# A change to a kernel

A Trainium2 kernel in raw Bass. Each change is traced through the code before it is run; then its result is given, and at the end why.

## The inputs

From the reference program:

~~~python
D_MODEL = 2048
BATCH = 1
SEQ = 256
DEPTH = 1
DEC_BATCH = 8
DEC_SEQ = 16
PAST_LEN = 256
CHUNK = 64
N_HEADS = 16
HEAD_DIM = 64
ATTN_W = N_HEADS * HEAD_DIM
POOL_WINDOWS = (2, 4, 8, 16)
POOL_GROUPS = 4
POOL_W = 1024
POOL_GW = POOL_W // POOL_GROUPS
POOL_OUT_GW = D_MODEL // POOL_GROUPS
POOL_HIST = 15
D_FF = 4 * D_MODEL
Q_BLOCK = 128
EPS = 1e-6
SCALE = HEAD_DIM ** -0.5
OFF_Q = 0
OFF_K = OFF_Q + ATTN_W
OFF_V = OFF_K + ATTN_W
OFF_F = OFF_V + ATTN_W
OFF_U = OFF_F + N_HEADS
OFF_GA = OFF_U + POOL_W
OFF_GB = OFF_GA + D_MODEL
IN_W = OFF_GB + D_MODEL
kernel_name = "fox_pool_gated_streaming_encoder"
_drawn_inputs = setup_inputs
def setup_inputs(seed: int = 0) -> dict:
    key = jax.random.key(seed)
    ks = jax.random.split(key, 24)
    f32 = jnp.float32
    nrm = lambda k, s, sc: jax.random.normal(k, s, f32) * sc
    gain = lambda k: 1.0 + 0.1 * jax.random.normal(k, (DEPTH, D_MODEL), f32)
    return {
        "x_prompt": nrm(ks[0], (BATCH, SEQ, D_MODEL), 1.0),
        "x_sample": nrm(ks[1], (DEC_BATCH, DEC_SEQ, D_MODEL), 1.0),
        "cache_k": nrm(ks[2], (DEPTH, DEC_BATCH, PAST_LEN, N_HEADS, HEAD_DIM), 1.0),
        "cache_v": nrm(ks[3], (DEPTH, DEC_BATCH, PAST_LEN, N_HEADS, HEAD_DIM), 1.0),
        "cache_logf": jax.nn.log_sigmoid(3.0 + nrm(ks[4], (DEPTH, DEC_BATCH, PAST_LEN, N_HEADS), 1.0)),
        "state_pool": nrm(ks[5], (DEPTH, DEC_BATCH, POOL_HIST, POOL_W), 1.0),
        "g_mix_pre": gain(ks[6]),
        "w_in": nrm(ks[7], (DEPTH, D_MODEL, IN_W), D_MODEL ** -0.5),
        "b_f": 3.0 + nrm(ks[8], (DEPTH, N_HEADS), 0.1),
        "w_attn_up": nrm(ks[9], (DEPTH, ATTN_W, D_MODEL), ATTN_W ** -0.5),
        "w_pool": nrm(ks[10], (DEPTH, POOL_GROUPS, POOL_GW, POOL_OUT_GW), POOL_GW ** -0.5),
        "pool_scale": gain(ks[11]),
        "w_out": nrm(ks[12], (DEPTH, D_MODEL, D_MODEL), D_MODEL ** -0.5),
        "g_mix_post": gain(ks[13]),
        "g_ffn_pre": gain(ks[14]),
        "w_ff1": nrm(ks[15], (DEPTH, D_MODEL, D_FF), D_MODEL ** -0.5),
        "w_ff2": nrm(ks[16], (DEPTH, D_FF, D_MODEL), D_FF ** -0.5),
        "g_ffn_post": gain(ks[17]),
    }
def setup_inputs(seed=0):
    import zlib
    import numpy as np
    out = dict(_drawn_inputs(seed))
    spreads = {}
    factors = {}
    for name, (base, spread) in spreads.items():
        noise = np.random.default_rng([zlib.crc32(name.encode()), seed]).standard_normal(out[name].shape)
        drawn = base * np.exp(spread * noise) if base else spread * noise
        out[name] = __import__('jax').numpy.asarray(drawn.astype(out[name].dtype))
    for name, factor in factors.items():
        out[name] = (out[name] * factor).astype(out[name].dtype)
    return out
~~~

## The kernel

This version passes the check below. Parts that the changes do not touch are left out, as marked.

~~~python
from contextlib import ExitStack
import concourse.bass as bass
from concourse import mybir
F32 = mybir.dt.float32
F32R = mybir.dt.float32r
I32 = mybir.dt.int32
ALU = mybir.AluOpType
ACT = mybir.ActivationFunctionType
P = 128
D = 2048
KD = D // P
SEQ = 256
BD = 8
QS = 16
PAST = 256
T = SEQ + BD * QS
# ... lines 17 to 42 left out
BATCH_KEYS = PAST // P
SCOL = PAST + P
# ... lines 45 to 71 left out
Q_BANK = ({"Q1": 4, "C31": 5, "Q3": 6, "Q2": 7, "Q7": 2, "Q5": 3, "E": 0, "Q6": 1, "Q4": 4},
# ... lines 73 to 89 left out
def streaming_encoder(nc, x_prompt, x_sample, cache_k, cache_v, cache_logf, state_pool,
# ... lines 91 to 116 left out
    ncs_dram = nc.dram_tensor("ncs_dram", [PAIRS, BD, 2, SCOL], F32, kind="Internal").ap()
    BASE = (nc.sbuf_base + 63) // 64 * 64
    at = [0]
    def place(name, shape, dt, offset=None):
        size = 4
        for n in shape[1:]:
            size *= n
        if offset is None:
            offset = at[0]
        at[0] = (offset + size + 31) // 32 * 32
        return nc.alloc_sbuf_tensor_at(name, shape, dt, offset=BASE + offset)
# ... lines 128 to 146 left out
    u_new = place("u_new", [P, PC, BD * QS], F32, BRB + 6 * 1024)
# ... lines 148 to 163 left out
    clf = place("clf", [P, BATCH_KEYS, BD * H], F32)
    logf_all = place("logf_all", [P, PAST + QS], F32)
    ncs = place("ncs", [P, SCOL], F32)
    gain_nat = place("gain_nat", [KD, 3, P], F32)
    ones = place("ones", [P, PAST + QS], F32)
# ... lines 169 to 187 left out
    cnt_f = place("cnt_f", [P, HIST], F32)
    mask_t = place("mask_t", [P, 2, P], F32)
    mx = place("mx", [P, 6], F32)
    nmx = place("nmx", [P, 6], F32)
    esum = place("esum", [P, 6], F32)
    erec = place("erec", [P, 6], F32)
    R = (at[0] + 63) // 64 * 64
    LIMIT = nc.sbuf_usable_end - BASE
    x_sb = place("x_sb", [P, TT, D], F32, R)
    pl_hi = place("pl_hi", [P, PC, T], F32R, R)
    pl_lo = place("pl_lo", [P, PC, T], F32R)
    u_p = place("u_p", [P, PC, HIST + SEQ], F32)
    u_s = place("u_s", [P, PC, BD, HIST + QS], F32)
    win_p = place("win_p", [P, 2, 2, HIST + SEQ], F32)
    win_s = place("win_s", [P, 2, 2, BD, HIST + QS], F32)
    st_nat = place("st_nat", [BD * HIST, POOLW], F32)
    pooled = place("pooled", [P, 2, T], F32, at[0] - 4 * KB)
# ... lines 205 to 211 stand in the diff
    vt = place("vt", [P, T], F32)
    k_nat = place("k_nat", [P, TT, P], F32)
    v_nat = place("v_nat", [P, TT, P], F32)
    bias_p = place("bias_p", [P, 2, SEQ], F32)
    bias_0 = place("bias_0", [P, 2, P], F32)
    bias_s = place("bias_s", [P, 2, SCOL], F32)
    s_p = place("s_p", [P, 2, P + SEQ], F32)
    s_s = place("s_s", [P, 2, SCOL], F32)
    pt_p = place("pt_p", [P, 2, P + SEQ], F32)
    pt_s = place("pt_s", [P, 2, SCOL], F32)
    o_nat = place("o_nat", [P, 2, P], F32)
    assert at[0] <= LIMIT, (at[0], LIMIT)
    sg_a = place("sg_a", [P, 2, T], F32, R)
    sg_b = place("sg_b", [P, 2, T], F32)
    mt_hi = place("mt_hi", [P, KD, T], F32R, R + 8 * KB)
    mt_lo = place("mt_lo", [P, KD, T], F32R)
    sig_b = place("sig_b", [P, KD, T], F32, R + 8 * KB)
# ... lines 229 to 247 left out
    with ExitStack() as ctx:
        ps = ctx.enter_context(nc.psum_tensor("ps", [P, 8, 512], F32))
# ... lines 250 to 253 left out
        G = [0, 1]
        TP = [2, 3]
        S = [4, 5, 6, 7]
# ... lines 257 to 305 left out
        tp_free = sems("tp_free", 2)
        s_full = sems("s_full", 4)
# ... lines 308 to 310 left out
        max_ready = sem("max_ready")
# ... lines 312 to 318 left out
        a_hi_ready, a_lo_ready = sem("a_hi_ready"), sem("a_lo_ready")
# ... lines 320 to 382 left out
        def later(index):
            return not isinstance(index, int) or index > 0
        @block.sync
        def _(sp):
# ... lines 387 to 451 left out
            def load_x(c0, r, lap, src, k, w):
# ... lines 453 to 459 left out
                else:
                    sp.wait_ge(lo_ready, freed(c0, r - XRAWS) + lap * (3 * CONVS))
                    if later(lap):
# ... lines 463 to 500 left out
        def _(pe):
# ... lines 502 to 504 left out
            def across(n, more, bank, tiles, k0, nk, x_hi, x_lo, k_last, parts=(0, 1), banks=None):
                slot = unit(n, more)
                w = tiles * P
                if banks is None:
                    banks = [bank + c for c in range(tiles)]
# ... lines 510 to 512 left out
                for k in range(nk // 2 * parts[0], nk // 2 * (parts[-1] + 1)):
                    for c in range(tiles):
                        out = ps[:, banks[c], 0:T]
                        cols = slice(c * P, (c + 1) * P)
                        kk = k0 + k
                        pe.matmul(out, wh[:, k, cols], x_hi[:, kk, :], start=(kk == 0), stop=False)
                        pe.matmul(out, wh[:, k, cols], x_lo[:, kk, :], start=False, stop=False)
                        last = pe.matmul(out, wl[:, k, cols], x_hi[:, kk, :], start=False,
# ... lines 521 to 524 left out
            def down(n, more, banks, k0, x_hi, x_lo, k_last, ended, tiles=(0, 1, 2), uses=1, kept=None):
# ... lines 526 to 535 left out
                for t in tiles:
                    out = ps[:, banks[t], :]
                    rows = slice(t * P, (t + 1) * P)
# ... lines 539 to 569 left out
            for q in range(8):
# ... lines 571 to 579 left out
                if q == 6:
                    pe.wait_ge(ht_lo_ready, KD)
                    pe.wait_ge(state_landed, 16)
                    for n in range(2):
                        for c in range(4):
                            last = pe.transpose(ps[:, 1 + n, c * P:c * P + BD * HIST],
                                                st_nat[:, (4 * n + c) * P:(4 * n + c + 1) * P],
                                                ident[0:BD * HIST, 0:BD * HIST])
                        last.then_inc(aux_psum, 1)
                    pe.wait_ge(clf_landed, 32)
                    for t in range(BATCH_KEYS):
                        last = pe.transpose(ps[:, 0, t * P:(t + 1) * P], clf[:, t, :], ident[:, :])
                    pe.wait_ge(gains_landed, 48)
                    for n in range(1, 3):
                        last = pe.transpose(ps[:, 0, PAST + n * KD:PAST + (n + 1) * KD], gain_nat[:, n, :],
# ... lines 595 to 608 left out
            for s, g in enumerate(ORDER):
# ... lines 610 to 613 left out
                for j in range(4):
                    if s > 0:
                        pe.wait_ge([brb_act, brb_act, brb_dve, brb_dve][j], 2 * (s - 1) + 1 + j % 2)
                    for k in range(2):
                        cols = slice(j * P, (j + 1) * P)
                        kk = 2 * g + k
                        pe.matmul(ps[:, j, 0:T], wh[:, k, cols], pl_hi[:, kk, :], start=(k == 0), stop=False)
                        pe.matmul(ps[:, j, 0:T], wh[:, k, cols], pl_lo[:, kk, :], start=False, stop=False)
                        last = pe.matmul(ps[:, j, 0:T], wl[:, k, cols], pl_hi[:, kk, :], start=False,
# ... lines 623 to 642 left out
            def rows_back(a, par):
                pe.wait_ge(k_saved, a + 1)
                pe.wait_ge(v_saved, a + 1)
                for x, src in ((0, kt[par]), (1, vt)):
                    if later(a):
                        pe.wait_ge(tp_free[x], a * 5)
# ... lines 649 to 652 left out
            def scores_prompt(a, par):
                pe.wait_ge(q_saved, a + 1)
                if later(a):
                    pe.wait_ge(a_lo_ready, a * 2)
                for h in range(2):
                    last = pe.matmul(ps[:, S[0], h * P:(h + 1) * P], qp[par][:, h, 0:P], kt[par][:, 0:P],
                                     start=True, stop=True)
                last.then_inc(s_full[0], 1)
                if later(a):
                    pe.wait_ge(onat_ready, a)
                for h in range(2):
                    last = pe.matmul(ps[:, S[1], h * SEQ:(h + 1) * SEQ], qp[par][:, h, P:SEQ],
                                     kt[par][:, 0:SEQ], start=True, stop=True)
                last.then_inc(s_full[1], 1)
            def cache_keys(a, half):
                if half == 0:
                    pe.wait_ge(kc_landed, a * 16 + 16)
                for x in range(2):
                    pe.wait_ge(tp_free[x], a * 5 + 1 + half)
                    for n in range(4):
# ... lines 673 to 696 stand in the diff
                    pe.wait_ge(tp_free[x], a * 5 + 3)
                    for n in range(3):
                        last = pe.transpose(ps[:, TP[x], n * P:(n + 1) * P], s_p[:, x, n * P:(n + 1) * P],
                                            ident[:, :])
                    last.then_inc(tp_full[x], 1)
            def turn_sample(a):
                for x in range(2):
                    pe.wait_ge(exp_ready, a * 6 + 5 + x)
                    pe.wait_ge(tp_free[x], a * 5 + 4)
                    for n in range(3):
                        last = pe.transpose(ps[:, TP[x], n * P:(n + 1) * P], s_s[:, x, n * P:(n + 1) * P],
                                            ident[:, :])
                    last.then_inc(tp_full[x], 1)
            def mix_prompt(a):
                pe.wait_ge(tp_free[0], a * 5 + 4)
                pe.wait_ge(tp_free[1], a * 5 + 4)
                pe.wait_ge(max_ready, a * 6 + 2)
                for h in range(2):
                    rows = slice(HD * h, HD * (h + 1))
                    pe.matmul(ps[rows, S[0], 0:P], v_nat[:, 0, rows], pt_p[:, h, 0:P],
                              start=True, stop=True, tile_position=(0, HD * h))
                    pe.matmul(ps[rows, S[0], P:SEQ], v_nat[:, 0, rows], pt_p[:, h, P:SEQ],
                              start=True, stop=False, tile_position=(0, HD * h))
                    last = pe.matmul(ps[rows, S[0], P:SEQ], v_nat[:, 1, rows], pt_p[:, h, SEQ:SEQ + P],
                                     start=False, stop=True, tile_position=(0, HD * h))
                last.then_inc(s_full[0], 1)
            def mix_sample(a):
                pe.wait_ge(tp_free[0], a * 5 + 5)
                pe.wait_ge(tp_free[1], a * 5 + 5)
                pe.wait_ge(vc_landed, a * 16 + 16)
                pe.wait_ge(max_ready, a * 6 + 4)
                for half in range(2):
                    cols = slice(half * P, (half + 1) * P)
                    for b in range(4):
                        for t in range(BATCH_KEYS):
                            rows = slice(32 * b, 32 * b + 32)
# ... lines 733 to 739 stand in the diff
            def turn_out(a):
                pe.wait_ge(onat_ready, a + 1)
                pe.wait_ge(max_ready, a * 6 + 5)
                for half in range(2):
                    last = pe.transpose(ps[:, S[2], half * P:(half + 1) * P], o_nat[:, half, :], ident[:, :])
                last.then_inc(s_full[2], 1)
            def proj(n, more, hp, half, which, parts=(0, 1)):
                if half == 0 and parts[0] == 0:
                    if which == 0 and later(hp):
                        pe.wait_ge(k_saved, hp)
                    if which == 1 and later(hp):
                        pe.wait_ge(v_saved, hp)
                    if which == 2:
                        pe.wait_ge(q_saved, hp + 1)
                bank = G[(par_of[0] + which) % 2]
                across(n, more, bank, 1, 8 * half, 8, ht_hi, ht_lo, KD - 1, parts)
            par_of = [0]
            def head_pair(n, more, hp, par, attend):
                par_of[0] = par
                a, pa = hp - 1, 1 - par
                proj(n, more, hp, 0, 0)
                if attend:
                    rows_back(a, pa)
                    scores_prompt(a, pa)
                proj(n + 1, more, hp, 1, 0)
                if attend:
# ... lines 766 to 777 stand in the diff
                    mix_prompt(a)
                proj(n + 5, more, hp, 1, 2, (0,))
                if attend:
                    mix_sample(a)
                proj(n + 5, more, hp, 1, 2, (1,))
                if attend:
                    turn_out(a)
            pe.wait_ge(brb_act, 2 * GROUPS)
            head_pair(U_HP, 0, 0, 0, False)
            pe.wait_ge(brb_dve, 2 * GROUPS)
            pe.wait_ge(unat_saved, 4)
            head_pair(U_HP + 6, 0, 1, 1, True)
            with pe.Fori(0, 3) as i:
                for j in range(2):
                    head_pair(U_HP + 12 + 6 * j, i * 2, i * 2 + (2 + j), j, True)
            def gate_a(n, more, q):
                return across(n + q, more, 0, 2, 4 * q, 4, ht_hi, ht_lo, KD - 1)
# ... lines 795 to 797 left out
            def branch_a(n, more, jp):
                for q in range(2):
                    across(n + 8 + q, more, 4, 2, 4 * q, 4, at_hi, at_lo, PAIRS - 1)
            def gate_pair(n, more, jp):
                pe.wait_ge(ga_ready, jp)
                for q in range(4):
                    gate_a(n, more, q)
                pe.wait_ge(gb_ready, jp)
                gate_b(n, more, jp)
                pe.wait_ge(ta_ready, jp)
                branch_a(n, more, jp)
            pe.wait_ge(q_saved, 8)
            pe.wait_ge(k_saved, 8)
            pe.wait_ge(v_saved, 8)
            gate_a(U_GATE, 0, 0)
            rows_back(7, 1)
            scores_prompt(7, 1)
# ... lines 815 to 824 stand in the diff
            mix_sample(7)
            turn_out(7)
            pe.wait_ge(tp_free[0], 8 * 5)
            pe.wait_ge(tp_free[1], 8 * 5)
            gate_b(U_GATE, 0, 0)
            pe.wait_ge(a_lo_ready, 16)
            branch_a(U_GATE, 0, 0)
            gate_pair(U_GATE + 10, 0, 1)
            def gate_group(n, g):
                mine, other = (OUTER, INNER) if g % 2 else (INNER, OUTER)
                if g == 1:
                    pe.wait_ge(ga_ready, 2)
                else:
                    pe.wait_ge(gb_ready, 2 * g)
                for q in range(8):
                    across(n + q, 0, 0, 4, 2 * q, 2, ht_hi, ht_lo, KD - 1, banks=mine)
                if g == 1:
# ... lines 842 to 994 left out
        def _(act):
            def slot(n, more):
# ... lines 997 to 1002 left out
                nc.scalar.copy(w_hi[:, u % RING, :], w_raw[:, u % RAWS, :]).then_inc(hi_ready, 1)
            act.wait_ge(ones_ready, 1)
            nc.scalar.activation(root_warm[:, :], ones[:, 0:TT], ACT.Sqrt)
            def square_x(t):
                cols = slice(0, D if t < TT - 1 else D // 2)
                act.wait_ge(x_landed[t], 16)
                nc.scalar.activation(junk0[:, cols], x_sb[:, t, cols], ACT.Square,
# ... lines 1010 to 1029 left out
            def pool_hi(s, g):
                act.wait_ge(pooled_ready, s + 1)
                nc.scalar.copy(pl_hi[:, 2 * g:2 * g + 2, :], pooled[:, :, :]).then_inc(pl_hi_ready, 1)
            def pool_input(g):
                b = 4 + 2 * (g % 2)
                nc.scalar.copy(u_p[:, 2 * g:2 * g + 2, HIST:HIST + SEQ], ps[:, b:b + 2, 0:SEQ]).then_inc(u_saved, 1)
                nc.scalar.copy(u_new[:, 2 * g:2 * g + 2, :], ps[:, b:b + 2, SEQ:T])
                for c in range(2):
                    last = nc.scalar.copy(u_s[:, 2 * g + c, :, HIST:HIST + QS],
# ... lines 1039 to 1042 left out
            for n in range(2):
                act.wait_ge(aux_psum, n + 1)
                src = ps[:, 1 + n, :].rearrange("p (c x) -> p c x", c=4)[:, :, 0:BD * HIST]
                for c in range(4):
                    last = nc.scalar.copy(u_s[:, 4 * n + c, :, 0:HIST],
# ... lines 1048 to 1082 left out
            def values_back(a):
                act.wait_ge(tp_full[1], a * 5 + 1)
                if later(a):
                    act.wait_ge(v_stored, a * 32)
                nc.scalar.copy(v_nat[:, :, :].rearrange("p t c -> p (t c)"),
                               ps[:, TP[1], 0:T]).then_inc(tp_free[1], 1)
            def exp_prompt(a):
                act.wait_ge(nmx_ready, a * 3 + 1)
                for qt, c0, c1 in ((0, 0, P), (1, P, P + SEQ)):
                    for h in range(2):
                        e = 2 * qt + h
                        nc.scalar.activation(s_p[:, h, c0:c1], s_p[:, h, c0:c1], ACT.Exp,
                                             bias=nmx[:, e:e + 1],
                                             accum_out=esum[:, e:e + 1]).then_inc(exp_ready, 1)
            def exp_sample(a, half):
                act.wait_ge(nmx_ready, a * 3 + 2 + half)
                e = 4 + half
                nc.scalar.activation(s_s[:, half, :], s_s[:, half, :], ACT.Exp, bias=nmx[:, e:e + 1],
# ... lines 1101 to 1107 stand in the diff
                nc.scalar.copy(pt_p[:, 1, :], ps[:, TP[1], 0:P + SEQ]).then_inc(tp_free[1], 1)
            def turned_sample(a):
                act.wait_ge(tp_full[1], a * 5 + 5)
                nc.scalar.copy(pt_s[:, 1, :], ps[:, TP[1], 0:SCOL]).then_inc(tp_free[1], 1)
            def out_prompt(a):
                act.wait_ge(s_full[0], a * 2 + 2)
                nc.scalar.copy(at_hi[:, bass.ds(a, 1), 0:SEQ], ps[:, S[0]:S[0] + 1, 0:SEQ]).then_inc(a_hi_ready, 1)
            def out_rows(a):
                act.wait_ge(s_full[1], a * 2 + 2)
                act.wait_ge(srec_ready, a + 1)
                for half in range(2):
                    last = nc.scalar.activation(o_nat[:, half, :], ps[:, S[1], half * P:(half + 1) * P],
                                                ACT.Copy, scale=erec[:, 4 + half:5 + half])
                last.then_inc(onat_ready, 1)
            def out_sample(a):
                act.wait_ge(s_full[2], a * 2 + 2)
                for h in range(2):
                    rows = slice(HD * h, HD * (h + 1))
                    src = ps[rows, S[2], 0:2 * P].rearrange("p (b h q) -> p b h q", h=2, q=QS)[:, :, h, :]
                    dst = at_hi[rows, bass.ds(a, 1), SEQ:T].rearrange("p o (b q) -> p (o b) q", q=QS)
                    last = nc.scalar.copy(dst, src)
                last.then_inc(a_hi_ready, 1)
            def queries(hp, par):
                act.wait_ge(unit_used, hp * 6 + (U_HP + 2))
                act.wait_ge(q_zero, 1)
                bank = G[par]
                for h in range(2):
                    rows = slice(HD * h, HD * (h + 1))
                    nc.scalar.mul(qp[par][rows, h, :], ps[rows, bank, 0:SEQ], SCALE)
                    last = nc.scalar.mul(qs[par][rows, :, h, :],
                                         ps[rows, bank, SEQ:T].rearrange("p (b q) -> p b q", q=QS), SCALE)
                last.then_inc(q_saved, 1)
            def values(hp, par):
                act.wait_ge(unit_used, hp * 6 + (U_HP + 6))
                nc.scalar.copy(vt[:, :], ps[:, G[par], 0:T]).then_inc(v_saved, 1)
            def head_pair(n, more, hp, par, attend):
                a = hp - 1
                slot(n, more)
                if attend:
                    values_back(a)
                    exp_prompt(a)
                slot(n + 1, more)
                queries(hp, par)
                if attend:
# ... lines 1152 to 1167 stand in the diff
                slot(n + 5, more)
                if attend:
                    out_prompt(a)
                    out_rows(a)
                values(hp, par)
                if attend:
                    out_sample(a)
            head_pair(U_HP, 0, 0, 0, False)
            head_pair(U_HP + 6, 0, 1, 1, True)
            with act.Fori(0, 3) as i:
                for j in range(2):
                    head_pair(U_HP + 12 + 6 * j, i * 2, i * 2 + (2 + j), j, True)
            def sigmoid_a(jp):
                act.wait_ge(unit_used, jp * 10 + (U_GATE + 4))
                if later(jp):
                    act.wait_ge(m_lo_ready, jp)
                nc.scalar.activation(sg_a[:, :, :], ps[:, 0:2, 0:T], ACT.Sigmoid).then_inc(ga_ready, 1)
# ... lines 1185 to 1187 left out
            def merged_hi(jp):
                act.wait_ge(m_ready, jp + 1)
                nc.scalar.copy(mt_hi[:, bass.ds(jp * 2, 2), :], sg_a[:, :, :]).then_inc(m_hi_ready, 1)
            def gate_pair(n, more, jp):
                slot(n, more)
                slot(n + 1, more)
                merged_hi(jp - 1)
                slot(n + 2, more)
                slot(n + 3, more)
                sigmoid_a(jp)
                for q in range(4, 8):
                    slot(n + q, more)
                sigmoid_b(jp)
                slot(n + 8, more)
                slot(n + 9, more)
            slot(U_GATE, 0)
            values_back(7)
            exp_prompt(7)
# ... lines 1206 to 1215 stand in the diff
            out_rows(7)
            out_sample(7)
            sigmoid_a(0)
            for q in range(4, 8):
                slot(U_GATE + q, 0)
            sigmoid_b(0)
            slot(U_GATE + 8, 0)
            slot(U_GATE + 9, 0)
            act.wait_ge(k_stored, 256)
            act.wait_ge(v_stored, 256)
            gate_pair(U_GATE + 10, 0, 1)
            def sigmoid_pair(g, h, side):
                jp = 2 * g + h
                banks = (OUTER if (g % 2) ^ side else INNER)[2 * h:2 * h + 2]
                out = (sig_b if side else sig_a)[:, 2 * jp:2 * jp + 2, :]
                nc.scalar.activation(out, ps[:, banks[0]:banks[0] + 2, 0:T],
                                     ACT.Sigmoid).then_inc(gb_ready if side else ga_ready, 1)
            def group_hi(jp):
                act.wait_ge(m_ready, jp + 1)
                nc.scalar.copy(mt_hi[:, 2 * jp:2 * jp + 2, :], brb[:, 2 * jp:2 * jp + 2, :]).then_inc(m_hi_ready, 1)
# ... lines 1236 to 1259 left out
            def kept_slot(n):
# ... lines 1261 to 1272 left out
                nc.scalar.copy(dst, w_raw[:, u % RAWS, :]).then_inc(hi_ready, 1)
# ... lines 1274 to 1290 left out
            def x2_square(t):
                for half in range(2):
                    use = 2 * t + half
                    cols = slice(half * (D // 2), (half + 1) * (D // 2))
# ... lines 1295 to 1297 left out
                    nc.scalar.activation(ps[:, 6:8, :].rearrange("p b n -> p (b n)"), xres[:, t, cols], ACT.Square,
# ... lines 1299 to 1313 left out
            def turned_z(t):
                act.wait_ge(zt_psum, t + 1)
                nc.scalar.copy(zf[:, :, :, t * P:(t + 1) * P],
# ... lines 1317 to 1354 left out
            def convert(c0, lap, k):
# ... lines 1356 to 1360 left out
                if c0 == NCHUNK - 1 and k == 31:
                    act.wait_ge(lo_ready, cb + 28)
                    nc.scalar.copy(end_hi[:, :], raw).then_inc(hi_ready, 1)
                    return
                act.wait_ge(unit_used, cb + k - RING + 1 + lap * (3 * CONVS))
                nc.scalar.copy(w_hi[:, (cb + k) % RING, :], raw).then_inc(hi_ready, 1)
            def blocks_hi(c, pr, nth, src):
                act.wait_ge(za_hi, c * 4 + nth)
                nc.scalar.copy(zb_hi[:, pr, 0:5, :].rearrange("p b c -> p (b c)"), src).then_inc(za_hi, 1)
# ... lines 1370 to 1376 left out
            def sums_hi(c, pr, nth):
                act.wait_ge(s_done, c * 4 + nth + 1)
                nc.scalar.copy(zb_hi[:, pr, 5:10, :], s_f[:, :, :]).then_inc(zs_hi, 1)
            def square_blocks(z):
                return z.rearrange("p e t -> p (e t)")[:, P:2 * T]
            def chunk(c0, lap, c):
                is_last = c0 == NCHUNK - 1
                order = (0, 1, 2, 3) if c0 else (2, 0, 1, 3)
                for pr in range(4) if c0 else range(2, 4):
# ... lines 1386 to 1398 left out
                    if is_last:
                        nc.scalar.copy(z_hi[:, 2 * pr:2 * pr + 2, :], z_sq[:, :, :]).then_inc(za_hi, 1)
# ... lines 1401 to 1435 left out
        def _(dve):
# ... lines 1437 to 1470 left out
            def normed_x(t, cols):
                nc.vector.tensor_scalar(x_sb[:, t, cols], x_sb[:, t, cols], rstd[:, 0, t:t + 1], None,
# ... lines 1473 to 1478 left out
            for t in range(TT - 1):
# ... lines 1480 to 1482 left out
                normed_x(t, slice(0, D))
# ... lines 1484 to 1490 left out
            normed_x(2, slice(0, D // 2))
            normed_x(2, slice(D // 2, D))
# ... lines 1493 to 1562 left out
            nc.vector.tensor_copy(logf_all[:, 0:PAST], ps[:, 0, 0:PAST]).then_inc(aux_saved, 1)
            nc.vector.tensor_copy(gains_t[:, 1:3, :].rearrange("p n k -> p (n k)"),
                                  ps[:, 0, PAST + KD:PAST + 3 * KD]).then_inc(aux_saved, 1)
# ... lines 1566 to 1634 left out
            nc.vector.tensor_tensor_scan(ncs[:, 0:PAST + QS], ones[:, :], logf_all[:, :], 0.0,
# ... lines 1636 to 1638 left out
            for b in range(1, BD):
                last = nc.vector.tensor_copy(ncs[:, PAST + QS * b:PAST + QS * (b + 1)],
                                             ncs[:, PAST:PAST + QS])
            last.then_inc(ncs_ready, 1)
            def keys_back(a):
                dve.wait_ge(tp_full[0], a * 5 + 1)
                if later(a):
                    dve.wait_ge(k_stored, a * 32)
                nc.vector.tensor_copy(k_nat[:, :, :].rearrange("p t c -> p (t c)"),
                                      ps[:, TP[0], 0:T]).then_inc(tp_free[0], 1)
            def biased(out, psum, bias, e):
                nc.vector.tensor_tensor_reduce(out, psum, bias, 1.0, LOWEST, ALU.add, ALU.max,
                                               mx[:, e:e + 1]).then_inc(max_ready, 1)
            def bias_prompt(a):
                for qt in range(2):
                    if qt == 0:
                        dve.wait_ge(bias_ready, a * 3 + 2)
                    dve.wait_ge(s_full[qt], a * 2 + 1)
                    dve.sem_inc(dve_waited, 1)
                    for h in range(2):
                        if qt == 0:
                            biased(s_p[:, h, 0:P], ps[:, S[0], h * P:(h + 1) * P], bias_0[:, h, :], h)
                        else:
                            biased(s_p[:, h, P:P + SEQ], ps[:, S[1], h * SEQ:(h + 1) * SEQ], bias_p[:, h, :],
                                   2 + h)
                dve.wait_ge(max_ready, a * 6 + 4)
                nc.vector.tensor_scalar(nmx[:, 0:4], mx[:, 0:4], -1.0, None, ALU.mult).then_inc(nmx_ready, 1)
            def bias_sample(a, half):
                if half == 0:
                    dve.wait_ge(bias_ready, a * 3 + 3)
                    dve.wait_ge(s_full[2], a * 2 + 1)
                else:
                    dve.wait_ge(s_full[3], a + 1)
                dve.sem_inc(dve_waited, 1)
                biased(s_s[:, half, :], ps[:, S[2 + half], 0:SCOL], bias_s[:, half, :], 4 + half)
                dve.wait_ge(max_ready, a * 6 + 5 + half)
                nc.vector.tensor_scalar(nmx[:, 4 + half:5 + half], mx[:, 4 + half:5 + half], -1.0, None,
# ... lines 1676 to 1682 stand in the diff
                nc.vector.reciprocal(erec[:, 0:4], esum[:, 0:4]).then_inc(erec_ready, 1)
                dve.wait_ge(erec_ready, a + 1)
                for e in range(4):
                    c = slice(0, P) if e < 2 else slice(P, P + SEQ)
                    last = nc.vector.tensor_scalar(s_p[:, e % 2, c], s_p[:, e % 2, c], erec[:, e:e + 1], None,
                                                   ALU.mult)
                last.then_inc(prob_ready, 1)
            def turned_prompt(a):
                dve.wait_ge(tp_full[0], a * 5 + 4)
                nc.vector.tensor_copy(pt_p[:, 0, :], ps[:, TP[0], 0:P + SEQ]).then_inc(tp_free[0], 1)
            def turned_sample(a):
                dve.wait_ge(tp_full[0], a * 5 + 5)
                nc.vector.tensor_copy(pt_s[:, 0, :], ps[:, TP[0], 0:SCOL]).then_inc(tp_free[0], 1)
            def recip_sample(a):
                dve.wait_ge(exp_ready, a * 6 + 6)
                nc.vector.reciprocal(erec[:, 4:6], esum[:, 4:6]).then_inc(srec_ready, 1)
            def out_prompt(a):
                dve.wait_ge(a_hi_ready, a * 2 + 1)
                nc.vector.tensor_tensor(at_lo[:, bass.ds(a, 1), 0:SEQ], ps[:, S[0]:S[0] + 1, 0:SEQ],
                                        f32(at_hi[:, bass.ds(a, 1), 0:SEQ]), ALU.subtract).then_inc(a_lo_ready, 1)
            def out_sample(a):
                dve.wait_ge(a_hi_ready, a * 2 + 2)
                for h in range(2):
                    rows = slice(HD * h, HD * (h + 1))
                    src = ps[rows, S[2], 0:2 * P].rearrange("p (b h q) -> p b h q", h=2, q=QS)[:, :, h, :]
                    hi = at_hi[rows, bass.ds(a, 1), SEQ:T].rearrange("p o (b q) -> p (o b) q", q=QS)
                    lo = at_lo[rows, bass.ds(a, 1), SEQ:T].rearrange("p o (b q) -> p (o b) q", q=QS)
                    last = nc.vector.tensor_tensor(lo, src, f32(hi), ALU.subtract)
                last.then_inc(a_lo_ready, 1)
            def keys(hp, par):
                dve.wait_ge(unit_used, hp * 6 + (U_HP + 4))
                dve.wait_ge(q_zero, 1)
                nc.vector.tensor_copy(kt[par][:, :], ps[:, G[1 - par], 0:T]).then_inc(k_saved, 1)
            def head_pair(n, more, hp, par, attend):
                a = hp - 1
                slot(n, more)
                if attend:
                    keys_back(a)
                    bias_prompt(a)
                slot(n + 1, more)
                if attend:
                    keys_in(a, 0)
# ... lines 1725 to 1737 stand in the diff
                    turned_sample(a)
                slot(n + 5, more)
                if attend:
                    out_prompt(a)
                    out_sample(a)
            slot(U_HP, 0)
            slot(U_HP + 1, 0)
            slot(U_HP + 2, 0)
            slot(U_HP + 3, 0)
            keys(0, 0)
            slot(U_HP + 4, 0)
            slot(U_HP + 5, 0)
            head_pair(U_HP + 6, 0, 1, 1, True)
            with dve.Fori(0, 3) as i:
                for j in range(2):
                    head_pair(U_HP + 12 + 6 * j, i * 2, i * 2 + (2 + j), j, True)
            def gated_a(jp):
                dve.wait_ge(unit_used, jp * 10 + (U_GATE + 10))
                dve.wait_ge(ga_ready, jp + 1)
                nc.vector.tensor_tensor(sg_a[:, :, :], ps[:, 4:6, 0:T], sg_a[:, :, :], ALU.mult).then_inc(ta_ready, 1)
            def merged_lo(jp):
                dve.wait_ge(m_hi_ready, jp + 1)
                nc.vector.tensor_tensor(mt_lo[:, bass.ds(jp * 2, 2), :], sg_a[:, :, :],
                                        f32(mt_hi[:, bass.ds(jp * 2, 2), :]), ALU.subtract).then_inc(m_lo_ready, 1)
            def gate_pair(n, more, jp):
                slot(n, more)
                slot(n + 1, more)
                merged_lo(jp - 1)
                for q in range(2, 10):
                    slot(n + q, more)
                gated_a(jp)
            slot(U_GATE, 0)
            keys_back(7)
            bias_prompt(7)
            slot(U_GATE + 1, 0)
# ... lines 1773 to 1782 stand in the diff
            out_prompt(7)
            out_sample(7)
            for q in range(4, 10):
                slot(U_GATE + q, 0)
            gated_a(0)
            gate_pair(U_GATE + 10, 0, 1)
            def group_gated(g, h):
                jp = 2 * g + h
                banks = (OUTER if g % 2 else INNER)[2 * h:2 * h + 2]
                out = sig_a[:, 2 * jp:2 * jp + 2, :]
                dve.wait_ge(ga_ready, jp + 1)
                nc.vector.tensor_tensor(out, ps[:, banks[0]:banks[0] + 2, 0:T], out, ALU.mult).then_inc(ta_ready, 1)
            def group_lo(jp):
                dve.wait_ge(m_hi_ready, jp + 1)
                nc.vector.tensor_tensor(mt_lo[:, 2 * jp:2 * jp + 2, :], brb[:, 2 * jp:2 * jp + 2, :],
                                        f32(mt_hi[:, 2 * jp:2 * jp + 2, :]), ALU.subtract).then_inc(m_lo_ready, 1)
# ... lines 1799 to 1826 left out
            def y_out(cg, t):
                cols = slice(512 * cg, 512 * cg + 512)
# ... lines 1829 to 1832 left out
                nc.vector.tensor_tensor(ybuf[:, t, cols], ps[:, 3 - 3 * (cg % 2) + t, :], g_post_r[:, cols],
# ... lines 1834 to 1843 left out
            def x2(t):
                if t == 0:
                    dve.wait_ge(xres_landed, 48)
                for half in range(2):
                    cols = slice(half * (D // 2), (half + 1) * (D // 2))
                    nc.vector.scalar_tensor_tensor(out=xres[:, t, cols], in0=ybuf[:, t, cols],
                                                   scalar=rstd[:, 1, t:t + 1], in1=xres[:, t, cols],
# ... lines 1851 to 1976 left out
            def evict(c0, lap, pair, q):
                bank = ps[:, Q_BANK[pair][q], :]
                dve.wait_ge(unit_used, U_FFN + CONVS * c0 + 16 + 14 * pair + CLOSED[q] + 1 + lap * (3 * CONVS))
                if c0 == 0:
                    nc.vector.tensor_copy(acc(pair, q), bank).then_inc(o_added, 1)
                else:
                    nc.vector.tensor_tensor(acc(pair, q), bank, acc(pair, q), ALU.add).then_inc(o_added, 1)
# ... lines 1984 to 2078 left out
            def added(c, cb, cg, t):
# ... lines 2080 to 2083 left out
                bank = [[4, 5, 6], [7, 0, 1]][cg % 2][t]
                if cg == 0 and t == 0:
                    dve.wait_ge(comb, 16)
                nc.vector.tensor_tensor(out_acc(t, cg), ps[:, bank, :], out_acc(t, cg), ALU.add).then_inc(o_added, 1)
            def gained(c, cg, t):
                if cg == 0 and t == 0:
                    dve.wait_ge(gfpost_landed, 16)
                cols = slice(512 * cg, 512 * cg + 512)
                dve.wait_ge(o_added, c * 18 + 3 * cg + t + 1)
                nc.vector.tensor_tensor(z_gain[:, t, cols], out_acc(t, cg), g_fpost_r[:, cols],
# ... lines 2094 to 2110 left out
        def _(pool):
# ... lines 2112 to 2124 left out
            for t in range(BATCH_KEYS):
# ... lines 2126 to 2157 left out
            for b in range(BD):
                pool.dma_start(logf_all[H * b:H * (b + 1), PAST:PAST + QS],
# ... lines 2160 to 2169 left out
            for b in range(BD):
# ... lines 2171 to 2176 left out
            for n in range(2):
                nc.gpsimd.memset(qp[n][:, :, :], 0.0)
                last = nc.gpsimd.memset(qs[n][:, :, :, :], 0.0)
            last.then_inc(q_zero, 1)
            pool.wait_ge(ncs_ready, 2)
            for b in range(BD):
# ... lines 2183 to 2186 left out
            def load_bias(a):
# ... lines 2188 to 2190 left out
                for half in range(2):
                    for b in range(4):
                        src = ncs_dram[bass.ds(a, 1), 4 * half + b, :, :]
                        src = src.rearrange("o h n -> h o n").broadcast_to([2, QS, SCOL])
# ... lines 2195 to 2203 left out
                nc.gpsimd.tensor_tensor(bias_s[:, :, PAST:SCOL], bias_s[:, :, PAST:SCOL], mask_new[:, :, :],
                                        ALU.add).then_inc(bias_ready, 1)
            def store_rows(a):
                cols = bass.ds(a * P, P)
                pool.wait_ge(tp_free[0], a * 5 + 1)
                pool.sem_inc(pool_waited, 1)
                pool.dma_start(kp_v[:, :, cols], k_nat[:, 0:2, :]).then_inc(k_stored, 16)
                pool.dma_start(ks_v[:, cols], k_nat[:, 2, :]).then_inc(k_stored, 16)
                pool.wait_ge(tp_free[1], a * 5 + 1)
                pool.sem_inc(pool_waited, 1)
                pool.dma_start(vp_v[:, :, cols], v_nat[:, 0:2, :]).then_inc(v_stored, 16)
                pool.dma_start(vs_v[:, cols], v_nat[:, 2, :]).then_inc(v_stored, 16)
# ... lines 2216 to 2218 left out
            with pool.Fori(0, 7) as a:
# ... lines 2220 to 2223 left out
                pool.wait_ge(max_ready, a * 6 + 6)
                load_bias(a + 1)
                pool.wait_ge(s_full[1], a * 2 + 2)
# ... lines 2227 to 2255 left out
            def weight_sum(c0, lap, c, pair, n):
# ... lines 2257 to 2261 left out
                def stored(role):
                    cols = slice(512 * (2 * pair + int(role[2]) - 1), 512 * (2 * pair + int(role[2])))
                    return wff2_h[int(role[1]) - 1][:, bass.ds(c * 4 + 2 * int(half), 2), cols]
# ... lines 2265 to 2278 left out
                if later(c):
# ... lines 2280 to 2300 left out
_OUTS = [(1, SEQ, D), (BD, QS, D), (1, 1, SEQ, H, HD), (1, 1, SEQ, H, HD), (1, 1, SEQ, H),
         (1, 1, HIST, POOLW), (1, BD, QS, H, HD), (1, BD, QS, H, HD), (1, BD, QS, H), (1, BD, HIST, POOLW)]
# ... lines 2303 to 2319 left out
~~~

## The check

Each version is built for the chip and then run in the instruction-level simulator with its race detector on. The run must end, and the outputs must be finite and agree with the reference within bounds. A version can fail by a data race, a semaphore race, a deadlock, NaN or inf, wrong values, a read of memory that it has not written, or a refusal by the build. The simulator fills memory that was never written with NaN and refuses most reads of bytes that still belong to an earlier tile. The race detector takes semaphore waits and drains, with what follows from them, as order. Queue order serves between TensorE's matmuls and transposes, except in the row-tile case below; on another engine it does not order a compute instruction's write after an earlier compute instruction's read, whatever the distance. It also counts as data races, when nothing orders them, two engines on one PSUM bank and 32-partition quadrant, reads included; two matmuls from different row tiles of one tiling mode into one bank and quadrant; and two Pool instructions in which different Q7 cores both read or both write the same 16 partitions, the cores being counted from each operand's start partition. A wait on an engine's compute instruction covers its earlier compute instructions. Most reads of SBUF or PSUM bytes last written under another tensor's name are refused, padding included.

## Change 1, to the kernel above

~~~diff
--- before.py
+++ after.py
@@ -205,7 +205,7 @@
     un_p = place("un_p", [QS, POOLW], F32)
     kc = place("kc", [P, BD * BATCH_KEYS, P], F32, R)
     vc = place("vc", [P, BD * BATCH_KEYS, P], F32)
-    kts = place("kts", [P, 4, PAST], F32)
+    kts = place("kts", [P, BD, PAST], F32)
     qp = [place(f"qp{n}", [P, 2, SEQ], F32) for n in range(2)]
     qs = [place(f"qs{n}", [P, BD, 2, QS], F32) for n in range(2)]
     kt = [place(f"kt{n}", [P, T], F32) for n in range(2)]
@@ -673,24 +673,22 @@
                         tile = (4 * half + 2 * x) * BATCH_KEYS + n
                         last = pe.transpose(ps[:, TP[x], n * P:(n + 1) * P], kc[:, tile, :], ident[:, :])
                     last.then_inc(tp_full[x], 1)
-            def scores_sample(a, par, half):
-                bank = S[2 + half]
-                if half == 0:
-                    if later(a):
-                        pe.wait_ge(a_lo_ready, a * 2)
-                else:
-                    if later(a):
-                        pe.wait_ge(max_ready, a * 6)
-                pe.wait_ge(tp_free[0], a * 5 + 2 + half)
-                pe.wait_ge(tp_free[1], a * 5 + 2 + half)
-                pe.matmul(ps[:, bank, PAST:SCOL],
-                          qs[par][:, 4 * half:4 * half + 4, :, :].rearrange("p b h q -> p (b h q)"),
-                          kt[par][:, SEQ:T], start=True, stop=True)
-                for b in range(4):
-                    last = pe.matmul(ps[32 * b:32 * b + 32, bank, 0:PAST],
-                                     qs[par][:, 4 * half + b, :, :].rearrange("p h q -> p (h q)"),
-                                     kts[:, b, :], start=True, stop=True, tile_position=(0, 32 * b))
-                last.then_inc(s_full[2 + half], 1)
+            def scores_sample(a, par):
+                if later(a):
+                    pe.wait_ge(a_lo_ready, a * 2)
+                    pe.wait_ge(max_ready, a * 6)
+                for half in range(2):
+                    pe.matmul(ps[:, S[2 + half], PAST:SCOL],
+                              qs[par][:, 4 * half:4 * half + 4, :, :].rearrange("p b h q -> p (b h q)"),
+                              kt[par][:, SEQ:T], start=True, stop=True)
+                pe.wait_ge(tp_free[0], a * 5 + 3)
+                pe.wait_ge(tp_free[1], a * 5 + 3)
+                for half in range(2):
+                    for b in range(4):
+                        last = pe.matmul(ps[32 * b:32 * b + 32, S[2 + half], 0:PAST],
+                                         qs[par][:, 4 * half + b, :, :].rearrange("p h q -> p (h q)"),
+                                         kts[:, 4 * half + b, :], start=True, stop=True, tile_position=(0, 32 * b))
+                    last.then_inc(s_full[2 + half], 1)
             def turn_prompt(a):
                 pe.wait_ge(prob_ready, a + 1)
                 for x in range(2):
@@ -733,7 +731,10 @@
                             pe.matmul(ps[rows, S[1], cols],
                                       pt_s[:, half, t * P + 32 * b:t * P + 32 * b + 32],
                                       vc[:, (4 * half + b) * BATCH_KEYS + t, :],
-                                      start=(t == 0), stop=(t == BATCH_KEYS - 1), tile_position=(0, 32 * b))
+                                      start=(half == 0 and t == 0), stop=(t == BATCH_KEYS - 1),
+                                      skip_group_check=True, tile_position=(0, 32 * b))
+                for half in range(2):
+                    cols = slice(half * P, (half + 1) * P)
                     last = pe.matmul(ps[:, S[1], cols], pt_s[:, half, PAST:SCOL], v_nat[:, 2, :],
                                      start=False, stop=True, skip_group_check=True)
                 last.then_inc(s_full[1], 1)
@@ -766,12 +767,11 @@
                     cache_keys(a, 0)
                 proj(n + 2, more, hp, 0, 1)
                 if attend:
-                    scores_sample(a, pa, 0)
                     cache_keys(a, 1)
                 proj(n + 3, more, hp, 1, 1)
                 if attend:
-                    scores_sample(a, pa, 1)
                     turn_prompt(a)
+                    scores_sample(a, pa)
                 proj(n + 4, more, hp, 0, 2)
                 if attend:
                     turn_sample(a)
@@ -815,10 +815,9 @@
             gate_a(U_GATE, 0, 1)
             cache_keys(7, 0)
             gate_a(U_GATE, 0, 2)
-            scores_sample(7, 1, 0)
             cache_keys(7, 1)
+            scores_sample(7, 1)
             gate_a(U_GATE, 0, 3)
-            scores_sample(7, 1, 1)
             turn_prompt(7)
             turn_sample(7)
             mix_prompt(7)
@@ -1101,7 +1100,7 @@
                                      accum_out=esum[:, e:e + 1]).then_inc(exp_ready, 1)
             def keys_in(a, half):
                 act.wait_ge(tp_full[1], a * 5 + 2 + half)
-                nc.scalar.copy(kts[:, 2:4, :].rearrange("p b s -> p (b s)"),
+                nc.scalar.copy(kts[:, 4 * half + 2:4 * half + 4, :].rearrange("p b s -> p (b s)"),
                                ps[:, TP[1], :]).then_inc(tp_free[1], 1)
             def turned_prompt(a):
                 act.wait_ge(tp_full[1], a * 5 + 4)
@@ -1152,16 +1151,16 @@
                     keys_in(a, 0)
                 slot(n + 2, more)
                 if attend:
-                    exp_sample(a, 0)
                     keys_in(a, 1)
                 slot(n + 3, more)
                 if attend:
-                    exp_sample(a, 1)
                     if not later(a):
                         act.wait_ge(pool_stored, 144)
                         act.wait_ge(nc_stored, 144)
                         act.wait_ge(logf_stored, 32)
                     turned_prompt(a)
+                    exp_sample(a, 0)
+                    exp_sample(a, 1)
                 slot(n + 4, more)
                 if attend:
                     turned_sample(a)
@@ -1206,10 +1205,10 @@
             slot(U_GATE + 1, 0)
             keys_in(7, 0)
             slot(U_GATE + 2, 0)
+            keys_in(7, 1)
             exp_sample(7, 0)
-            keys_in(7, 1)
+            exp_sample(7, 1)
             slot(U_GATE + 3, 0)
-            exp_sample(7, 1)
             turned_prompt(7)
             turned_sample(7)
             out_prompt(7)
@@ -1676,7 +1675,7 @@
                                         ALU.mult).then_inc(nmx_ready, 1)
             def keys_in(a, half):
                 dve.wait_ge(tp_full[0], a * 5 + 2 + half)
-                nc.vector.tensor_copy(kts[:, 0:2, :].rearrange("p b s -> p (b s)"),
+                nc.vector.tensor_copy(kts[:, 4 * half:4 * half + 2, :].rearrange("p b s -> p (b s)"),
                                       ps[:, TP[0], :]).then_inc(tp_free[0], 1)
             def normalise_prompt(a):
                 dve.wait_ge(exp_ready, a * 6 + 4)
@@ -1725,13 +1724,13 @@
                     normalise_prompt(a)
                 slot(n + 2, more)
                 if attend:
-                    bias_sample(a, 0)
                     keys_in(a, 1)
                 slot(n + 3, more)
                 keys(hp, par)
                 if attend:
+                    turned_prompt(a)
+                    bias_sample(a, 0)
                     bias_sample(a, 1)
-                    turned_prompt(a)
                 slot(n + 4, more)
                 if attend:
                     recip_sample(a)
@@ -1773,10 +1772,10 @@
             keys_in(7, 0)
             normalise_prompt(7)
             slot(U_GATE + 2, 0)
+            keys_in(7, 1)
             bias_sample(7, 0)
-            keys_in(7, 1)
+            bias_sample(7, 1)
             slot(U_GATE + 3, 0)
-            bias_sample(7, 1)
             turned_prompt(7)
             recip_sample(7)
             turned_sample(7)
~~~

### Trace

1. The hunks, in order.
- `kts` grows from `[P, 4, PAST]` to `[P, BD, PAST]`. Later tensors in the region move up 4096 bytes.
- PE `scores_sample` loses its half argument. Banks S[2]=6 and S[3]=7; semaphores a_lo_ready, max_ready, tp_free, s_full[2..3].
- PE `mix_sample`: start only at half 0, t 0; the `v_nat` matmuls move to a second loop. Bank S[1]=5.
- PE `head_pair` and tail: both score halves go after `cache_keys(a, 1)`, and after `turn_prompt` in `head_pair`.
- ACT and DVE `keys_in`: destination becomes 4*half+2..+4 and 4*half..+2.
- ACT and DVE `head_pair`: `turned_prompt`, then both sample halves. In the tail, both sample halves follow `keys_in(7, 1)`.

2. Offsets from R, in bytes: kc 0, vc 8192, kts 16384..24576, qp 24576..28672, qs ..30720, kt ..33792, vt ..35328, k_nat ..36864, v_nat ..38400, bias_p ..40448, bias_0 ..41472, bias_s ..44544, s_p ..47616, s_s ..50688, pt_p ..53760, pt_s ..56832, o_nat ..57856. The old end was 53760. Does it fit? `mt_lo` begins at 8192+24576 and ends at 57344, in a version that builds. The new end exceeds that by 512 bytes. Lines defining R are left out, so the total cannot be formed. A refusal needs the room to lie inside that 512-byte window.

3. Which aliases are new? Older tensors: pl_lo 12288..24576, u_p 24576..33248, u_s 33248..41184, win_p 41184..45520, win_s 45536..49504, st_nat 49504..53600, pooled 49504..52576, un_p 52576..56672. `un_p` is the late one, since its stores count into pool_stored. New overlaps with it are pt_p[:,1] (52224..53760), pt_s (53760..56832); pt_p[:,0] ends at 52224 and misses it.

4. Is pt_s[:,0], written by DVE, ordered after the un_p store? ACT waits `pool_stored, 144` before `turned_prompt(0)`, which covers its own pt_p[:,1]. In the new order `exp_sample(0, 0)` follows that wait. `turn_sample` needs `exp_ready, a * 6 + 5`, that is 5, then raises tp_full[0] to 5, which DVE awaits before writing pt_s[:,0]. The order holds. o_nat begins at 56832, past un_p.

5. s_s now touches win_s, st_nat and pooled. DVE writes it after s_full[2]=1, raised by PE after all pool matmuls and the `st_nat` transposes. s_p touches the windows, and s_full[0] covers it likewise. vt and k_nat touch u_s; their producers wait on PE units after the pool groups, whose pl_hi came through pooled_ready. The ends of these chains are printed; the engine computing the windows is left out.

6. Pool's memset of qp now lands on u_p pairs 0..3 instead of pl_lo; qs formerly reached only the tail of pair 0. Does the memset follow the PE reads of u_p for un_p? The guarding lines (2160 to 2176) and those reads are left out. The old memset already covered pl_lo's last pairs and u_p pair 0's tail, so it needed the matmuls finished and pair 0's late read finished. Whether the same wait reaches pairs 1..3 stays open, as a small risk.

7. bias_s now lies on win_p. `load_bias(0)` stands after `ncs_ready, 2`, raised by the DVE copies of ncs, so every earlier DVE instruction is covered. Pool's windows, if any, are left out.

8. kts contents, a=0. PE transposes four tiles per x: half 0, x=0 are batches 0,1; x=1 batches 2,3; half 1 gives 4,5 and 6,7. DVE writes 0:2 then 4:6; ACT writes 2:4 then 6:8. The read is `kts[:, 4 * half + b, :]`, all eight written, after tp_free[0] and [1] reach 3. Each copy moves 512 columns, matching two batches of 256. Correct.

9. Can kts at a=1 be overwritten under PE reads of a=0? `keys_in(1, 0)` waits tp_full=7, incremented by transposes after `scores_sample(0)` in the PE queue. Per the Trainium skill on TensorE, matmuls complete in program order. For a=7 the count is 37, behind the score matmuls of a=6. It closes.

10. Score banks. Bank 6 was last read by `out_sample(a-1)`: ACT's a_hi_ready precedes DVE's a_lo_ready = 2a. Bank 7 was last read by `bias_sample(a-1, 1)`: max_ready = 6a. Both waits stand before the first matmul. At a=0 neither applies, but `turn_prompt(0)` has already passed prob_ready and tp_free 3, and `unat_saved, 4` passed earlier. The two full-width matmuls precede the tp_free waits yet read only qs and kt, covered by q_saved in `scores_prompt` and k_saved in `rows_back`.

11. Do the band matmuls with start=True harm columns 256..383? The Trainium skill (PSUM) says the flag clears bits, not data, and nothing accumulates there later. DVE reads bank 6 after s_full[2] while PE writes bank 7: different banks.

12. `mix_sample`. For band b at half 0, t=0, start clears the bits of quadrant b over all of bank 5. t=1 adds. At half 1, t=0, columns 128..255 have clear bits, so start=False overwrites and sets them; t=1 adds. Then each `v_nat` matmul adds to set bits over all four quadrants. Had half 1 kept start=True, half 0's bits would be gone before its `v_nat` matmul, so the flag change matches the loop split. All matmuls use row position 0, so no row-tile collision. Bank 5 is free by max_ready 6a+4. One s_full[1] increment remains, as before.

13. Deadlock in `head_pair`? PE: turn_prompt needs prob_ready from `normalise_prompt`, before `keys_in(a, 1)`. DVE, after `keys` (satisfied by proj n+3), takes tp_full[0]=5a+4, then s_full[2], s_full[3]. ACT takes tp_full[1]=5a+4, then nmx_ready 3a+2, 3a+3. PE issues turn_prompt, then scores, with tp_free 5a+3 needed, then proj n+4. No cycle. `pool_stored` does not visibly depend on a sample exp; its producers are left out.

14. Tail, a=7: PE raises tp_full to 38, waits tp_free 38, scores, then gate_a 3. DVE does keys_in, both bias halves, slot U_GATE+3; ACT does keys_in, both exps, slot U_GATE+3. turn_prompt follows with tp_full 39, turn_sample 40. Counts match, `8 * 5` included.

15. Semaphores and small tensors. tp_free[0] is raised only by DVE, tp_free[1] only by ACT, exp_ready only by ACT, max_ready only by DVE, so no wait can be met by another engine's increment. `nmx[:, 4]` at a+1 is rewritten after s_full[2], behind turn_sample(a) and thus the exp that read it. `erec[:, 4:6]` at a+1 waits exp_ready 6(a+1)+6, after ACT's `out_rows(a)`. `mx[:, 4]` reuse follows through nmx_ready, the exp and PE.

16. Pool: `load_bias(a + 1)` waits max_ready 6a+6, after both bias_s reads. The kc reload wait (lines 2220 to 2223) is left out; one that formerly secured `cache_keys(a, 1)` still follows the same transposes.

17. Weighing: no printed line yields a fault. The riskiest accesses are pt_s[:,0] on un_p, closed by `act.wait_ge(pool_stored, 144)` through `pe.wait_ge(exp_ready, a * 6 + 5 + x)`, and the half 1 accumulation, closed by `start=(half == 0 and t == 0)`. Residual risk is the memset over u_p (a race) and the unseen space total. The forecast is that it passes.

Verdict before the run: it passes the check (chance of passing: 82 in 100).

### Result

The version passed the check.

## Why change 1 passed

A near version deadlocked:

~~~text
DeadlockException: Deadlock detected!
simulate(): machine quiescent with 28 timeline(s) still parked — deadlock:
  core 0 I-10330: parked on SemWait { wait: SyncWait { sync_type: semaphore, id: 183, ant_name: Some("nmx_ready"), wait_mode: sem_ge_imm, wait_value: Some(2), wait_reg: None }, receive_overhead_ns: 8 }
  core 0 I-12712: parked on SemWait { wait: SyncWait { sync_type: semaphore, id: 176, ant_name: Some("s_full2"), wait_mode: sem_ge_imm, wait_value: Some(1), wait_reg: None }, receive_overhead_ns: 11 }
[cut]
~~~

From that version to this one:

~~~diff
--- before.py
+++ after.py
@@ -1152,9 +1152,7 @@
                 slot(n + 2, more)
                 if attend:
-                    exp_sample(a, 0)
                     keys_in(a, 1)
                 slot(n + 3, more)
                 if attend:
-                    exp_sample(a, 1)
                     if not later(a):
                         act.wait_ge(pool_stored, 144)
@@ -1162,4 +1160,6 @@
                         act.wait_ge(logf_stored, 32)
                     turned_prompt(a)
+                    exp_sample(a, 0)
+                    exp_sample(a, 1)
                 slot(n + 4, more)
                 if attend:
@@ -1206,8 +1206,8 @@
             keys_in(7, 0)
             slot(U_GATE + 2, 0)
+            keys_in(7, 1)
             exp_sample(7, 0)
-            keys_in(7, 1)
+            exp_sample(7, 1)
             slot(U_GATE + 3, 0)
-            exp_sample(7, 1)
             turned_prompt(7)
             turned_sample(7)
@@ -1725,11 +1725,11 @@
                 slot(n + 2, more)
                 if attend:
-                    bias_sample(a, 0)
                     keys_in(a, 1)
                 slot(n + 3, more)
                 keys(hp, par)
                 if attend:
+                    turned_prompt(a)
+                    bias_sample(a, 0)
                     bias_sample(a, 1)
-                    turned_prompt(a)
                 slot(n + 4, more)
                 if attend:
@@ -1773,8 +1773,8 @@
             normalise_prompt(7)
             slot(U_GATE + 2, 0)
+            keys_in(7, 1)
             bias_sample(7, 0)
-            keys_in(7, 1)
+            bias_sample(7, 1)
             slot(U_GATE + 3, 0)
-            bias_sample(7, 1)
             turned_prompt(7)
             recip_sample(7)
~~~

The change makes the band matmuls of both halves of `scores_sample` wait for `tp_free[0]` and `tp_free[1]` at `a * 5 + 3`. The third increment on each side comes from `keys_in(a, 1)`, on DVE and on ACT. Each engine must therefore issue that copy before it waits for anything the scores produce.

The near version did not. Its ACT ran `exp_sample(a, 0)` before `keys_in(a, 1)`, and its DVE ran `bias_sample(a, 0)` before it. At a=0 the message fits exactly: `nmx_ready` waits for 2 (`a * 3 + 2`) and `s_full2` for 1 (`a * 2 + 1`). DVE waits for the scores, the scores need two copies that are never reached, and ACT waits for DVE. The printed part of the message does not name the wait at which PE itself stops: `turn_prompt` also waits for `tp_free[x]` at `a * 5 + 3`, and before it `proj(n + 3, ...)` uses weights that ACT and DVE convert in `slot`, in lines left out. The rule comes from the code's own queue order and waits.

In the passing version `keys_in(a, 1)` stands first on both engines, in `head_pair` and in the tail. The tail had the same cycle in the near version, not run, since a=0 stopped first.

`head_pair` issues `turn_prompt` before the scores and DVE issues `turned_prompt` before the sample biases; these agree. The wider `kts` holds all eight batches at once, and `start=(half == 0 and t == 0)` keeps half 0's bits set until its `v_nat` matmul.

On a chip. No chip run of this version is shown, and a pass in the simulator leaves that open.

The trace in hindsight. The forecast was right. Steps 13 and 14 decided it: with `keys_in(a, 1)` first, tp_free reaches 5a+3 (38 in the tail) and no cycle remains.

Step 6 is false: "qs formerly reached only the tail of pair 0". The old qs ran from 24576 to 26624, and one u_p index takes 1084 bytes, so it covered all of index 0 and 964 bytes of index 1. The new qp and qs run from 24576 to 30720, reaching indices 0 to 5, so the doubt over "pairs 1..3" was too narrow.

Steps 2, 5, 6, 7, 13 and 16 rested partly on left-out lines. The result settles for the simulator the space doubt, the memset, the windows under bias_s, pool_stored and the kc reload.

To carry over. When split work is merged behind a later wait, check on every engine that the copies which satisfy that wait are issued before any wait on the merged work's result, in the loop body and in the unrolled tail.
